# A change to a kernel

A Trainium2 kernel in raw Bass. Each change is traced through the code before it is run; then its result is given, and at the end why.

## The inputs

From the reference program:

~~~python
D_MODEL = 1024
BATCH = 1
SEQ = 512
DEPTH = 1
CHUNK = 64
ROPE_THETA = 10000.0
RMS_EPS = 1e-6
NEG_INF = -1e30
A_HEADS = 8
A_HEAD_DIM = 64
A_WIDTH = A_HEADS * A_HEAD_DIM
IDX_HEADS = 8
IDX_DIM = 64
IDX_ROPE_DIM = 32
TOPK_MAX = 256
SPARSE_Q_BLOCK = 32
B_HEADS = 8
B_NOPE_DIM = 64
B_ROPE_DIM = 32
B_QK_DIM = B_NOPE_DIM + B_ROPE_DIM
B_V_DIM = 64
B_WIDTH = B_HEADS * B_V_DIM
Q_LORA = 384
KV_LORA = 256
DENSE_Q_BLOCK = 128
D_MIX = A_WIDTH + B_WIDTH
IN_SPLITS = (A_WIDTH, A_WIDTH, A_WIDTH, A_WIDTH, IDX_HEADS * IDX_DIM, IDX_DIM, IDX_HEADS,
             Q_LORA, KV_LORA, B_ROPE_DIM, B_WIDTH)
D_IN = 4 * A_WIDTH + IDX_HEADS * IDX_DIM + IDX_DIM + IDX_HEADS + Q_LORA + KV_LORA + B_ROPE_DIM + B_WIDTH
DEPTH_2 = 4
N_MIXERS = 3
BLOCK = 128
N_BUCKETS = 32
MAX_DISTANCE = 128
N_BIAS_CH = 16
DA_HEADS = 8
DA_QK_DIM = 64
DA_V_DIM = 2 * DA_QK_DIM
SB_HEADS = 16
SB_DIM = D_MODEL // SB_HEADS
SW_Q_HEADS = 16
SW_KV_HEADS = 4
SW_DIM = 64
SW_WINDOW = 128
D_FF = 2752
def setup_inputs(seed=0):
    out = dict(first_inputs(seed))
    for name, value in second_inputs(seed + 1).items():
        if name != "x":
            out[name + "_2"] = value
    return out
def setup_inputs(seed=0):
    import zlib
    import numpy as np
    out = dict(_drawn_inputs(seed))
    spreads = {}
    factors = {'norm_gain': 3.956,
     'a_q_norm': 8.0,
     'a_k_norm': 8.0,
     'b_q_latent_norm': 8.0,
     'b_kv_latent_norm': 8.0,
     'b_q_norm': 8.0,
     'b_k_norm': 8.0,
     'sw_sinks_2': 64.0,
     'rel_bias_2': 2.798,
     'attn_norm_2': 8.0,
     'ffn_norm_2': 8.0,
     'da_lambda_2': 8.0,
     'da_subln_2': 8.0,
     'sw_w_qkv_2': 5.435,
     'ffn_conv_b_2': 8.0}
    for name, (base, spread) in spreads.items():
        noise = np.random.default_rng([zlib.crc32(name.encode()), seed]).standard_normal(out[name].shape)
        drawn = base * np.exp(spread * noise) if base else spread * noise
        out[name] = __import__('jax').numpy.asarray(drawn.astype(out[name].dtype))
    for name, factor in factors.items():
        out[name] = (out[name] * factor).astype(out[name].dtype)
    return out
~~~

## The kernel

This version passes the check below. Parts that the changes do not touch are left out, as marked.

~~~python
from contextlib import ExitStack
from itertools import chain as joined
import math
import numpy as np
import concourse.bass as bass
from concourse import mybir
F32 = mybir.dt.float32
F32R = mybir.dt.float32r
ALU = mybir.AluOpType
ACT = mybir.ActivationFunctionType
AX = mybir.AxisListType
P = 128
S = 512
D = 1024
KT = D // P
TT = S // P
# ... lines 17 to 26 left out
N_LAYERS = 4
# ... lines 28 to 30 left out
DOWN_K = (8, 8, 6)
# ... lines 32 to 37 left out
RESULT = (slice(0, 4), slice(4, 6), slice(6, 8))
TOEP = 640
BLOCK_OFF = (0, 128, 384, 768)
PACKED = 1280
BAND_OFF = (0, 128, 384, 640)
CAUSAL_W = [P * (i + 1) for i in range(TT)]
TURN_BASE = (0, 512, 1024, 896)
CAUSAL_TURN = [[(BLOCK_OFF[i] + P * k, TURN_BASE[k] + P * (i - k)) for k in range(i + 1)] for i in range(TT)]
BAND = [(P * max(i - 1, 0), P * min(i + 1, 2)) for i in range(TT)]
# ... lines 47 to 49 left out
MIXER = ("diff", "stick", "window", "diff")
C_NORM0 = 0
C_ATTN = C_NORM0 + KT
C_FFN = C_ATTN + N_LAYERS * KT
C_FINAL = C_FFN + N_LAYERS * KT
# ... lines 55 to 58 left out
N_COLS = C_CONV + N_LAYERS * F_TILES * 8
# ... lines 60 to 68 left out
class Stage:
    def __init__(self, base, totals):
        self.base, self.totals = base, totals
    def at(self, name, k):
        return self.base.get(name, 0) + k
    def after(self, **signals):
        return Stage({**self.base, **{k: self.base.get(k, 0) + v for k, v in signals.items()}}, self.totals)
    def slot(self, name, k, n):
        return (self.base.get(name, 0) + k) % n
# ... lines 78 to 85 left out
def pair_units():
# ... lines 87 to 91 left out
    return {u: n for n, u in enumerate(order)}
# ... lines 93 to 96 left out
GATE_UNITS = {u: n for n, u in enumerate(GATES)}
# ... lines 98 to 101 left out
def some_after(table, unit, first=0):
    done = first + sum(table[:unit])
    return range(done, done + table[unit])
ROOTS = {"q_latent": (0, 0, TT), "q_b": (1, 0, 32), "kv_latent": (2, 32, TT), "k_b": (3, 32, 32),
         "k_a": (4, 0, 32), "q_a": (5, 32, 32)}
TILES = KT
# ... lines 108 to 114 stand in the diff
WINDOW_Q_UNIT = [2, 3] + [t + 4 for t in range(2, TILES)]
WINDOW_V_UNIT = 5
HI_AT = {"diff": {3: (0, 1), 4: (1, 0), 5: (1, 2), 6: (2, 1), 7: (3, 0), 8: (3, 2), 9: (4, 1), 10: (5, 0),
                  11: (5, 2), 12: (6, 1), 13: (7, 0), 14: (8, 0)}}
HI_AT["stick"] = {**HI_AT["diff"], 14: (8, 1)}
HI_AT["window"] = {4: (0, 1), 5: (1, 2), 6: (4, 0), 7: (6, 0), 8: (7, 2)}
def plan_stages():
    def residual(parts):
        return {"piece": 4 * parts, "unit_ready": 8, "unit_taken": 8, "part_used": 4 * (parts - 1),
                "sq_ready": KT, "sq_added": KT - 1, "xh_ready": KT, "xl_ready": KT}
    def last_residual(parts):
        return {"piece": 4 * parts, "unit_ready": 9, "unit_taken": 9, "part_used": 3 * (parts - 1),
                "sq_ready": KT + 1, "sq_added": KT, "gained": KT + 1}
    def linear(pieces, units, **extra):
        return {"piece": pieces, "unit_ready": units, "unit_taken": units, **extra}
    def mix(mixer):
        n = len(PIECES_OF[mixer])
        t = {"piece": n, "pu_ready": 2 * n, "pu_taken": 2 * n, "su_ready": 8 * TILES, "su_taken": 8 * TILES,
             "r_turned": 1, "rtok_ready": 1, "pv_done": TILES, "oh_ready": TILES, "ol_ready": TILES}
# ... lines 134 to 139 stand in the diff
            t.update(absed=16, expabs=16, lned=16, above_ready=16, scanned=64, arg_ready=16)
        else:
            t.update(exped=64, sunk=16, lsum=16, rl_ready=16, normed=64)
# ... lines 143 to 145 left out
    plan = [("first", {"xh_ready": KT, "xl_ready": KT, "sq_ready": KT, "sq_added": KT - 1}),
# ... lines 147 to 154 left out
            ("attn", {"piece": 1, "unit_ready": len(UNITS), "unit_taken": len(UNITS), "gate_ready": 8,
                      "exped": 8 * PAIRS, "rl_ready": 2 * PAIRS,
                      "normed": TT * PAIRS, "normed_1": TT * PAIRS, "turned": 2 * PAIRS, "at_ready": 2 * PAIRS,
                      "pv_done": PAIRS, "o_taken": PAIRS, "oh_ready": PAIRS, "ol_ready": PAIRS}),
            ("w_out", residual(1))]
    for l in range(N_LAYERS):
        plan.append((f"norm_a{l}", norm))
        plan.append((f"mix{l}", mix(MIXER[l])))
        plan += [(f"w_o{l}", residual(1)),
# ... lines 164 to 167 left out
                 (f"down{l}", (last_residual if l == N_LAYERS - 1 else residual)(len(DOWN_K)))]
    plan += [("norm_last", {name: 2 * n for name, n in norm.items()}),
             ("final", {"out_ready": 2 * len(RESULT)})]
    stages, at = {}, {}
    for name, totals in plan:
        stages[name] = Stage(dict(at), totals)
        for k, v in totals.items():
            at[k] = at.get(k, 0) + v
    return stages, piece_ends(stages)
def piece_ends(stages):
    ends = []
    for name, b in stages.items():
        for j in range(b.totals.get("piece", 0)):
            if name.startswith("mix"):
# ... lines 182 to 204 left out
def vector_pieces(stages):
    return [b.at("piece", 3) for name, b in stages.items() if name.startswith("w_o")]
def project_bank(m, unit):
    return m.turn[:, 512 * (unit - 2):512 * (unit - 1)] if unit in (2, 3) else m.ring[unit % 2][:]
def index_banks(m):
    return [m.turn[:, 0:512], m.turn[:, 512:1024], m.turn[:, 1024:1536], m.out[:]]
class Memory:
    def __init__(self, nc, ctx):
# ... lines 213 to 269 left out
        self.ct_h = [self.at(f"ct_h{k}", [P, S], at[0], F32R) for k, at in enumerate(ct_at)]
        self.ct_l = [self.at(f"ct_l{k}", [P, S], at[1], F32R) for k, at in enumerate(ct_at)]
        self.csq = [self.at(f"csq{k}", [P, S], at[2]) for k, at in enumerate(ct_at)]
# ... lines 273 to 297 left out
        self.relu = [[self.at(f"relu{j}{i}", [P, CAUSAL_W[i]], relu_at[j][i - 1]) for i in range(1, TT)]
                     for j in range(2)]
        self.mask = self.at("mask", [P, PACKED], o + 24576)
        assert self.place["xl"] == xh_at + 16384
        self.e_1 = [[self.at(f"e_1{i}{j}", [P, PACKED], xh_at + 10240 * i + 5120 * j) for j in range(2)]
                    for i in range(2)]
        self.at_1 = [self.at(f"at_1{j}", [P, PACKED], xh_at + 20480 + 5120 * j) for j in range(2)]
# ... lines 305 to 307 left out
            self.at(f"o1l{4 + f}", [P, S], o + 49152 + 3072 * f, F32R) for f in range(4)]
        o = base
        self.oh = self.at("oh", [P, KT, S], o, F32R)
        self.ol = self.at("ol", [P, KT, S], o + 16384, F32R)
# ... lines 312 to 320 stand in the diff
        self.z = [self.at(f"z{i}", [P, PACKED], o + 49152 + 5120 * i) for i in range(4)]
        self.sp = [self.at(f"sp{i}", [P, PACKED], o + 69632 + 5120 * i) for i in range(2)]
        self.aT_s = [self.at(f"aT_s{i}", [P, PACKED], o + 79872 + 5120 * i) for i in range(2)]
        self.above = self.at("above", [P, PACKED], o + 90112)
# ... lines 325 to 338 left out
        self.ring = [psum(f"ring{i}", 512) for i in range(4)]
        self.turn = psum("turn", 1536)
# ... lines 341 to 348 left out
    def at(self, name, shape, offset, dt=F32):
        self.place[name] = offset
        return self.nc.alloc_sbuf_tensor_at(name, shape, dt, offset=offset)
# ... lines 352 to 358 left out
def three_passes(pe, out, w_hi, w_lo, x_hi, x_lo, first, last, weights_stationary=True):
# ... lines 360 to 362 left out
    for n, (stationary, moving) in enumerate(passes):
        ins = pe.matmul(out, stationary, moving, start=first and n == 0, stop=last and n == 2)
    return ins
def tensor_program(pe, m, st, plan):
    by_vector = vector_pieces(st)
    def wait_piece(b, k):
        p = b.at("piece", k)
        if p in by_vector:
            pe.wait_ge(m["own_lo"], by_vector.index(p) + 1)
        else:
            pe.wait_ge(m["lo_done"], p - sum(v < p for v in by_vector))
# ... lines 374 to 376 left out
    def feature_group(slot, half, k, x, out):
        w = slice(k * 256 + half * P, k * 256 + (half + 1) * P)
        return three_passes(pe, out, m.whi[slot][:, w], m.wlo[slot][:, w], *x, k == 0, k == KT - 1)
    def first_piece(b, nb, signal):
        wait_piece(b, 0)
        slot = b.slot("piece", 0, SLOTS)
        out = [m.ring[b.slot("unit_ready", half, 4)][:] for half in range(2)]
        for half in range(2):
# ... lines 385 to 391 left out
        for half in range(2):
# ... lines 393 to 399 left out
        for half in range(2):
# ... lines 401 to 413 left out
        for half in range(2):
# ... lines 415 to 425 left out
        for lo, n in ((0, 512), (512, TOEP - 512)):
# ... lines 427 to 478 left out
    def expand_unit(b, n, j, t, lo, cols, width, tiles, sums=iter(()), first=True, last=True):
# ... lines 480 to 516 left out
    def index_pair(k):
        f, i = k // (TT - 1), 1 + k % (TT - 1)
        pe.wait_ge(m["ix_taken"], f + 2)
        for j in range(2):
            part = slice(64 * j, 64 * j + 64)
            pe.matmul(index_bank(INDEX_TURNS + 2 * k + j)[:, 0:CAUSAL_W[i]], m.qip[f][part, i * P:(i + 1) * P],
                      m.kip[part, 0:CAUSAL_W[i]], start=True, stop=True).then_inc(m["ix_ready"], 1)
# ... lines 524 to 573 left out
        for n, unit in enumerate(GATES):
# ... lines 575 to 581 left out
    def attn(b, ob):
# ... lines 583 to 601 left out
        def turn(p, j):
            pe.wait_ge(m["at_ready"], b.at("at_ready", 2 * p + j))
            pe.wait_ge(m[("normed", "normed_1")[j]], b.at(("normed", "normed_1")[j], TT * (p + 1)))
            turn_blocks(m.e_1[p % 2][j], [x for i in range(TT) for x in CAUSAL_TURN[i]]).then_inc(m["turned"], 1)
        def pv(p):
            pe.wait_ge(m["at_ready"], b.at("at_ready", 2 * p + 2))
# ... lines 608 to 615 left out
            ins.then_inc(m["pv_done"], 1)
# ... lines 617 to 657 left out
    def residual(b, xs_of, parts, first=0, groups=4):
        split = "ol_ready" if len(parts) == 1 else "hl_ready"
        tiles = sum(parts)
        for g in range(first, groups):
            for c, nk in enumerate(parts):
# ... lines 663 to 665 left out
                for half in range(2):
# ... lines 667 to 669 left out
                    for k in range(nk):
                        w = slice(k * 256 + half * P, k * 256 + (half + 1) * P)
                        kk = sum(parts[:c]) + k
                        if g == 0 and half == 0:
                            pe.wait_ge(m[split], b.at(split, kk + 1 - tiles))
# ... lines 675 to 684 left out
    def last_features(b, nb):
        def part(unit, c, half, tok):
# ... lines 687 to 690 left out
            for k in range(DOWN_K[c]):
                w = slice(k * 256 + half * P, k * 256 + (half + 1) * P)
                kk = sum(DOWN_K[:c]) + k
# ... lines 694 to 701 left out
        for c in range(len(DOWN_K)):
            wait_piece(b, 3 * len(DOWN_K) + c)
            for _ in part(6, c, 0, slice(0, S)):
# ... lines 705 to 707 left out
        for c in range(len(DOWN_K)):
            for k, _ in enumerate(part(8, c, 1, TOKENS[1])):
# ... lines 710 to 718 left out
    def project(b, mixer, nb):
        yield from first_piece(b, nb, "pu_ready")
        for p, kind in list(enumerate(PIECES_OF[mixer]))[1:]:
# ... lines 722 to 724 left out
            slot = b.slot("piece", p, SLOTS)
            for half in range(2):
                unit = 2 * p + half
                if unit >= 4:
                    pe.wait_ge(m["pu_taken"], b.at("pu_taken", unit - 1 if unit >= 6 else unit - 3))
# ... lines 730 to 744 left out
    def early_out(b, mb, ol):
        def quantum(u, k):
            pe.wait_ge(m["ol_ready"], b.at("ol_ready", k + 1 - KT))
            slot = b.slot("piece", u // 2, SLOTS)
            return feature_group(slot, u % 2, k, (m.oh[:, k, :], ol[:, k, :]), m.ring[u][:])
        for u in range(4):
            if u % 2 == 0:
                wait_piece(b, u // 2)
            if u < 2:
                pe.wait_ge(m["pu_taken"], mb.at("pu_taken", mb.totals["pu_taken"] - 1 + u))
            else:
                pe.wait_ge(m["su_taken"], mb.at("su_taken", mb.totals["su_taken"] - 3 + u))
# ... lines 757 to 765 left out
    def score_pair(b, t, i, qs, ks, lo, n):
        for j in range(2):
            u = 8 * t + 2 * i + j
            if u < 2:
                pe.wait_ge(m["unit_taken"], b.at("unit_taken", 0))
            else:
                pe.wait_ge(m["su_taken"], b.at("su_taken", u - 1))
# ... lines 773 to 778 stand in the diff
        return ins
    class Work:
        def __init__(self, *parts):
            self.quanta, self.done = joined(*parts), 0
# ... lines 783 to 791 left out
    def mix_diff(b, nb, ob):
        work, starts = Work(project(b, "diff", nb), early_out(ob, b, m.ol)), STARTS["diff"]
        def turn(h):
            pe.wait_ge(m["at_ready"], b.at("at_ready", h))
            if h == 0:
                pe.wait_ge(m["pu_taken"], b.at("pu_taken", 4))
# ... lines 798 to 801 left out
        def pv(h):
            pe.wait_ge(m["at_ready"], b.at("at_ready", h + 1))
            pe.wait_ge(m["ov_ready"], b.at("ov_ready", h))
            pe.wait_ge(m["pu_taken"], b.at("pu_taken", V_UNIT[h // 2] + 1))
# ... lines 806 to 821 stand in the diff
                work.fill(2)
            if t >= 1:
                pv(t - 1)
            work.fill(4 if last else 6)
# ... lines 826 to 828 left out
            turn(t)
# ... lines 830 to 834 left out
    def mix_stick(b, nb, ob):
        work, starts = Work(project(b, "stick", nb), early_out(ob, b, m.ol)), STARTS["stick"]
        def turn(h):
            pe.wait_ge(m["arg_ready"], b.at("arg_ready", h + 1))
            pe.wait_ge(m["at_ready"], b.at("at_ready", h))
            if h == 0:
                pe.wait_ge(m["pu_taken"], b.at("pu_taken", 4))
            turn_blocks(m.z[h % 4], [x for i in range(TT) for x in CAUSAL_TURN[i]]).then_inc(m["turned"], 1)
        def pv(h):
            pe.wait_ge(m["at_ready"], b.at("at_ready", 2 * h + 2))
            pe.wait_ge(m["ol_ready"], b.at("ol_ready", h))
            pe.wait_ge(m["pu_taken"], b.at("pu_taken", V_UNIT[h // 2] + 1))
            for kk in range(TT):
                at = TURN_BASE[kk]
                for j in range(2):
                    c = 128 * (h % 2) + 64 * j
                    ins = pe.matmul(m.out[64 * j:64 * j + 64, kk * P:S], m.v[h // 2 % 2][:, kk, c:c + 64],
                                    m.aT_s[j][:, at:at + S - kk * P], start=kk == 0, stop=kk == TT - 1)
            ins.then_inc(m["pv_done"], 1)
        for t in range(TILES + 1):
            if t < TILES:
                work.fill_to(starts[t])
                if t >= SUMS_AHEAD:
                    turn(2 * t - 2)
                pe.wait_ge(m["pu_taken"], b.at("pu_taken", K_UNIT[t] + 1))
                for i in range(TT):
                    score_pair(b, t, i, m.qt[t % 2], m.kt[t % 2], 0, CAUSAL_W[i])
                    work.fill(1)
                work.fill(12 if t >= SUMS_AHEAD else 10)
            if t >= 1:
                if t < SUMS_AHEAD or t == TILES:
                    turn(2 * t - 2)
                    work.fill(6 if t < TILES else 3)
                turn(2 * t - 1)
# ... lines 869 to 871 left out
    def mix_window(b, nb, ob):
        work, starts = Work(project(b, "window", nb), early_out(ob, b, m.ol)), STARTS["window"]
        def turn(h):
            pe.wait_ge(m["at_ready"], b.at("at_ready", h))
            pe.wait_ge(m["normed"], b.at("normed", TT * (h + 1)))
            if h == 0:
                pe.wait_ge(m["pu_taken"], b.at("pu_taken", 4))
            turn_blocks(m.e_w[h % 4], [x for i in range(TT) for x in BAND_TURN[i]]).then_inc(m["turned"], 1)
        def pv(h):
            pe.wait_ge(m["at_ready"], b.at("at_ready", 2 * h + 2))
            pe.wait_ge(m["ol_ready"], b.at("ol_ready", h))
            pe.wait_ge(m["pu_taken"], b.at("pu_taken", WINDOW_V_UNIT + 1))
            for i in range(TT):
                for kk in range(max(i - 1, 0), i + 1):
                    at, c = kk * 256 + (i - kk) * P, 64 * (h // 2)
                    for j in range(2):
                        ins = pe.matmul(m.out[64 * j:64 * j + 64, i * P:(i + 1) * P], m.v_w[:, kk, c:c + 64],
                                        m.at_w[j][:, at:at + P], start=kk == max(i - 1, 0), stop=kk == i)
            ins.then_inc(m["pv_done"], 1)
        for t in range(TILES + 2):
            if t < TILES:
                work.fill_to(starts[t])
                pe.wait_ge(m["pu_taken"], b.at("pu_taken", WINDOW_Q_UNIT[t] + 1))
                for i in range(TT):
                    lo, n = BAND[i]
# ... lines 897 to 902 left out
            if 1 <= t < TILES + 1:
                if t == 1:
                    work.fill(3)
                turn(2 * t - 2)
                work.fill(2)
                turn(2 * t - 1)
                work.fill(2 if t < TILES else 3)
        work.finish()
    def up(b, nb):
# ... lines 912 to 916 left out
        slot, unit = b.slot("piece", LAST, SLOTS), 2 * LAST
        wait_unit_free(b, unit + 1)
        for k in range(KT):
            w = slice(k * P, (k + 1) * P)
# ... lines 921 to 923 left out
    for name in plan:
        b = st[name]
# ... lines 926 to 939 left out
        elif name == "attn":
            attn(b, st["w_out"])
        elif name == "w_out":
            residual(b, lambda k: (m.o1h[(k + 4) % KT][:], m.o1l[(k + 4) % KT][:]), (KT,), 2)
        elif name.startswith("mix"):
            run = {"diff": mix_diff, "stick": mix_stick, "window": mix_window}[MIXER[int(name[-1])]]
            run(b, st[f"norm_a{name[-1]}"], st[f"w_o{name[-1]}"])
        elif name.startswith("w_o"):
            residual(b, lambda k: (m.oh[:, k, :], m.ol[:, k, :]), (KT,), 2)
        elif name.startswith("up"):
            up(b, st[f"norm_f{name[-1]}"])
        elif name.startswith("down"):
            last = name == LAST_DOWN
            residual(b, lambda k: (m.hh[:, k, :], m.hl[:, k, :]), DOWN_K, groups=3 if last else 4)
            if last:
                last_features(b, st["norm_last"])
def pool_program(pool, m, st, n_pieces):
    b = st["attn"]
    by_vector = vector_pieces(st)
    def normalise(p):
        pool.wait_ge(m["rl_ready"], b.at("rl_ready", 2 * p + 2))
        for i in range(TT):
            row = m.e_1[p % 2][1][:, BLOCK_OFF[i]:BLOCK_OFF[i] + CAUSAL_W[i]]
            pool.tensor_scalar(row, row, m.rl[:, p % 2, 1, i:i + 1], None, ALU.mult).then_inc(m["normed_1"], 1)
    def norm_queries(k, half):
        x = (rearranged(m.q_b, "p h t c -> p (h t) c"), rearranged(m.q_a, "p t f (h c) -> p (t f h) c", c=A_DIM))[k]
        part = x[:, 16 * half:16 * half + 16]
# ... lines 967 to 972 stand in the diff
        if p == b.at("piece", 3):
            for pair in range(PAIRS):
                normalise(pair)
        if p in by_vector:
# ... lines 977 to 979 left out
        for q in range(4):
            part = slice(512 * q, 512 * q + 512)
            ins = pool.tensor_tensor(m.wlo[slot][:, part], m.raw[slot][:, part], m.whi[slot][:, part].bitcast(F32),
                                     ALU.subtract)
# ... lines 984 to 989 stand in the diff
        sp.dma_start(m.h[:, 2 * q:2 * q + 2, :], d["x"][:, 2 * q:2 * q + 2, :]).then_inc(m[f"x_landed{q}"], 16)
        sp.dma_start(m.raw[0][:, 512 * q:512 * q + 512],
                     d["pieces"][0][:, 512 * q:512 * q + 512]).then_inc(m[f"first_landed{q}"], 16)
# ... lines 993 to 1013 left out
def scalar_program(act, m, d, st, plan, n_pieces, out):
    def split_hi(b, j):
        p = b.at("piece", j)
# ... lines 1017 to 1019 left out
        act.activation(m.whi[p % SLOTS][:], m.raw[p % SLOTS][:], ACT.Copy).then_inc(m["hi_done"], 1)
    def split_x(b, k, gain):
        act.activation(m.xh[:, k, :], m.h[:, k, :], ACT.Copy,
# ... lines 1023 to 1028 left out
    def first(b):
        act.preload_act_table_set("natural_log_exp_and_others")
        act.wait_ge(m["gain_landed"], 16)
        for k in range(KT):
            if k % 2 == 0:
                q = k // 2
                part = slice(512 * q, 512 * q + 512)
                act.wait_ge(m[f"first_landed{q}"], 16)
                act.activation(m.whi[0][:, part], m.raw[0][:, part], ACT.Copy).then_inc(m["first_hi"], 1)
# ... lines 1038 to 1050 left out
        n, at, groups = ROOTS[name]
# ... lines 1052 to 1065 left out
    def latent_tile(b, u, k):
        gain = m.cols[:, C_LATENT + k:C_LATENT + k + 1]
        act.wait_ge(m["unit_ready"], b.at("unit_ready", u + 1))
        unit = m.ring[b.slot("unit_ready", u, 4)]
        act.activation(m.ct_h[k][:], unit[:], ACT.Copy, scale=gain).then_inc(m["ct_hi"], 1)
# ... lines 1071 to 1098 left out
        for u, unit in enumerate((2, 3, 6, 7)):
# ... lines 1100 to 1112 left out
    def expand_q(b):
# ... lines 1114 to 1116 left out
        for n in range(UQ_UNITS):
            j, t = divmod(n, TT)
            act.wait_ge(m["unit_ready"], b.at("unit_ready", n + 1))
            act.activation(m.q_b[:, 4 * j:4 * j + 4, t, :],
                           m.ring[b.slot("unit_ready", n, 4)][:, 0:384].rearrange("p (h c) -> p h c", c=B_QK),
                           ACT.Copy, scale=m.latent_scale[:, 1, t:t + 1]).then_inc(m["unit_taken"], 1)
# ... lines 1123 to 1128 left out
    def expand_kv(b):
# ... lines 1130 to 1132 left out
        for n in range(KV_UNITS):
# ... lines 1134 to 1138 left out
            act.activation(m.v_b[:, t, 256 * half:256 * half + 256].rearrange("p (h c) -> p h c", c=64),
                           unit[:, :, B_NOPE:128], ACT.Copy, scale=scale).then_inc(m["unit_taken"], 1)
# ... lines 1141 to 1193 left out
    def attn(b):
        def exps(p):
            for j, i in pair_scores(p):
                act.wait_ge(m["unit_taken"], b.at("unit_taken", UNITS[("score", p, j, i)] + 1))
                row = m.e_1[p % 2][j][:, BLOCK_OFF[i]:BLOCK_OFF[i] + CAUSAL_W[i]]
                act.activation(row, row, ACT.Exp, bias=m.nmax[:, p % 2, j, i:i + 1], scale=-1.0,
                               accum_out=m.lsum[:, p % 2, j, i:i + 1]).then_inc(m["exped"], 1)
        def take_turned(p, j):
            act.wait_ge(m["turned"], b.at("turned", 2 * p + j + 1))
            if p >= 1:
                act.wait_ge(m["pv_done"], b.at("pv_done", p))
            act.activation(m.at_1[j][:], m.turn[:, 0:PACKED], ACT.Copy).then_inc(m["at_ready"], 1)
        def out_high(p):
            act.wait_ge(m["o_taken"], b.at("o_taken", p + 1))
            act.activation(m.o1h[(p + 4) % 8][:], m.ot[p % 2][:], ACT.Copy).then_inc(m["oh_ready"], 1)
# ... lines 1209 to 1232 left out
    def tile_exps(b, t, i, e, widths, offs):
        for j in range(2):
            act.wait_ge(m["su_taken"], b.at("su_taken", 8 * t + 2 * i + j + 1))
# ... lines 1236 to 1254 stand in the diff
                act.activation(m.oh[:, h, :], m.od[h % 3][:], ACT.Copy, scale=scale).then_inc(m["oh_ready"], 1)
            if t < TILES:
                for i in range(TT):
                    tile_exps(b, t, i, lambda j: m.e[t % 2][j], CAUSAL_W, BLOCK_OFF)
                if t + 2 < TILES:
                    load_bias(t + 2)
            hi_at(b, "diff", t, 1)
            if 1 <= t < TILES + 1:
                h = t - 1
                act.wait_ge(m["o_taken"], b.at("o_taken", h + 1))
                if h >= 2:
# ... lines 1266 to 1277 stand in the diff
    def mix_stick(b):
        act.dma_start(m.strict[:], d["strict"]).then_inc(m["strict_landed"], 16)
        split_hi(b, 2)
        def softplus(h):
            t, j = divmod(h, 2)
            sp = m.sp[j][:]
            act.wait_ge(m["su_taken"], b.at("su_taken", 8 * t + 7 + j))
# ... lines 1285 to 1291 left out
        def above_zero(h):
            act.wait_ge(m["su_taken"], b.at("su_taken", 8 * (h // 2) + 7 + h % 2))
            act.wait_ge(m["scanned"], b.at("scanned", TT * h))
            act.activation(m.above[:], m.z[h % 4][:], ACT.Relu).then_inc(m["above_ready"], 1)
        def weights(h):
            act.wait_ge(m["turned"], b.at("turned", h + 1))
            if h >= 2:
                act.wait_ge(m["pv_done"], b.at("pv_done", h // 2))
            act.activation(m.aT_s[h % 2][:], m.turn[:, 0:PACKED], ACT.Exp).then_inc(m["at_ready"], 1)
        for t in range(TILES + 1):
            hi_at(b, "stick", t, 0)
# ... lines 1303 to 1311 left out
            hi_at(b, "stick", t, 1)
# ... lines 1313 to 1320 left out
            hi_at(b, "stick", t, 2)
    def mix_window(b):
# ... lines 1323 to 1328 left out
        def weights(h):
            act.wait_ge(m["turned"], b.at("turned", h + 1))
            if h >= 2:
                act.wait_ge(m["pv_done"], b.at("pv_done", h // 2))
            act.activation(m.at_w[h % 2][:], m.turn[:, 0:896], ACT.Copy).then_inc(m["at_ready"], 1)
# ... lines 1334 to 1368 left out
        for half, tok in enumerate(TOKENS):
# ... lines 1370 to 1419 left out
def vector_program(dve, m, st, plan):
# ... lines 1421 to 1428 left out
    by_vector = vector_pieces(st)
# ... lines 1430 to 1432 left out
    def split_lo(b, k, gain):
        dve.wait_ge(m["xh_ready"], b.at("xh_ready", k + 1))
        dve.scalar_tensor_tensor(m.xl[:, k, :], m.h[:, k, :], m.cols[:, gain + k:gain + k + 1],
                                 m.xh[:, k, :].bitcast(F32), ALU.mult, ALU.subtract).then_inc(m["xl_ready"], 1)
# ... lines 1437 to 1447 left out
    def first(b):
        dve.memset(m.ones[:], 1.0).then_inc(m["set_up"], 1)
        for k in range(KT):
            if k % 2 == 0:
                part = slice(256 * k, 256 * k + 512)
                dve.wait_ge(m["first_hi"], k // 2 + 1)
                dve.tensor_tensor(m.wlo[0][:, part], m.raw[0][:, part], m.whi[0][:, part].bitcast(F32),
                                  ALU.subtract).then_inc(m["first_lo"], 1)
# ... lines 1456 to 1462 left out
    def bias_diagonals():
        dve.wait_ge(m["diag_made"], 1)
        dve.tensor_scalar(m.diag[:, 0:S], m.turn[0:N_CH, 0:S], -1.0, None, ALU.mult).then_inc(m["diag_ready"], 1)
# ... lines 1466 to 1501 left out
        n, at, groups = ROOTS[name]
# ... lines 1503 to 1509 left out
        n, at, groups = ROOTS[name]
# ... lines 1511 to 1526 left out
        for table, at in zip(tables, gains):
# ... lines 1528 to 1532 left out
    def latent_low(b, u, k):
        dve.wait_ge(m["ct_hi"], {4: 2, 2: 4, 3: 6, 0: 8, 1: 10}[k])
        dve.scalar_tensor_tensor(m.ct_l[k][:], ring(b, u)[:], m.cols[:, C_LATENT + k:C_LATENT + k + 1],
                                 m.ct_h[k][:].bitcast(F32), ALU.mult, ALU.subtract).then_inc(m["unit_taken"], 1)
# ... lines 1537 to 1539 left out
        dve.tensor_copy(m.misc_f[0:MISC, :], m.ring[1][0:MISC, :]).then_inc(m["unit_taken"], 1)
# ... lines 1541 to 1575 left out
        at = ROOTS[name][1]
# ... lines 1577 to 1656 left out
        dve.tensor_tensor(m.gate[:, (u + 4) % 8, :], ring(b, unit)[:], m.r[:], ALU.mult).then_inc(m["unit_taken"], 1)
    def gates(b):
        dve.wait_ge(m["unit_taken"], b.at("unit_taken", 0))
        for n, unit in enumerate(GATES):
# ... lines 1661 to 1676 left out
    def pick_round(t):
# ... lines 1678 to 1682 left out
        for i in range(1, TT):
            own.done(dve.match_replace(m.mask[:, BLOCK_OFF[i]:BLOCK_OFF[i] + CAUSAL_W[i]], m.w8[:, i - 1, :],
                                       left[i - 1], PICKED))
    def make_mask():
        own.settle()
        own.done(dve.tensor_copy(m.mask[:, 0:P], m.chunk[:, 3 * P:S]))
        own.done(dve.tensor_scalar(m.mask[:, P:PACKED], m.mask[:, P:PACKED], PICKED / 2, BIG, ALU.is_gt, ALU.mult))
        own.settle()
    def attn(b):
        def scores(p):
            for j, i in pair_scores(p):
                if p >= 2:
                    dve.wait_ge(m["turned"], b.at("turned", 2 * p - 2 if p >= PAIRS_B else 2 * (p - 2) + j + 1))
                k, n = UNITS[("score", p, j, i)], CAUSAL_W[i]
                bias = m.chunk[:, 3 * P - P * i:S] if p < PAIRS_B else m.mask[:, BLOCK_OFF[i]:BLOCK_OFF[i] + n]
                wait_unit(b, k)
                dve.tensor_tensor_reduce(m.e_1[p % 2][j][:, BLOCK_OFF[i]:BLOCK_OFF[i] + n], ring(b, k)[:, 0:n],
                                         bias, 1.0, 3e38, ALU.add, ALU.min,
                                         m.nmax[:, p % 2, j, i:i + 1]).then_inc(m["unit_taken"], 1)
        def take_reciprocal(p, j):
            last = max(n for n, u in enumerate(pair_scores(p)) if u[0] == j)
            dve.wait_ge(m["exped"], b.at("exped", 8 * p + last + 1))
            dve.reciprocal(m.rl[:, p % 2, j, :], m.lsum[:, p % 2, j, :]).then_inc(m["rl_ready"], 1)
        def normalise(p):
            dve.wait_ge(m["rl_ready"], b.at("rl_ready", 2 * p + 1))
            for i in range(TT):
                row = m.e_1[p % 2][0][:, BLOCK_OFF[i]:BLOCK_OFF[i] + CAUSAL_W[i]]
# ... lines 1710 to 1713 left out
        def gate(p):
            dve.wait_ge(m["pv_done"], b.at("pv_done", p + 1))
            dve.tensor_tensor(m.ot[p % 2][:], m.out[:], m.gate[:, (p + 4) % 8, :], ALU.mult).then_inc(m["o_taken"], 1)
        def low(p):
            f = (p + 4) % 8
            dve.wait_ge(m["oh_ready"], b.at("oh_ready", p + 1))
            dve.tensor_tensor(m.o1l[f][:], m.ot[p % 2][:], m.o1h[f][:].bitcast(F32),
                              ALU.subtract).then_inc(m["ol_ready"], 1)
# ... lines 1722 to 1747 left out
    def take_v(b, unit, v, half):
        dve.wait_ge(m["pu_ready"], b.at("pu_ready", unit + 1))
        dve.tensor_tensor(v[:, 2 * half:2 * half + 2, :], project_bank(m, unit).rearrange("p (t c) -> p t c", t=2),
                          rtok_spread(half, 256), ALU.mult).then_inc(m["pu_taken"], 1)
    def take_feature(b, unit, dst, factor):
# ... lines 1753 to 1759 stand in the diff
        if n == 4 and g == 0:
            take_rtok(b)
# ... lines 1762 to 1767 stand in the diff
    def mix_diff(b, layer):
        slot = MIXER[:layer].count("diff")
# ... lines 1770 to 1777 stand in the diff
                if t >= 2:
                    dve.wait_ge(m["turned"], b.at("turned", t - 1))
                for i in range(TT):
                    for j in range(2):
                        u, n = 8 * t + 2 * i + j, CAUSAL_W[i]
                        dve.wait_ge(m["su_ready"], b.at("su_ready", u + 1))
                        dve.tensor_tensor_reduce(block(t, j, i), m.ring[2 + j][:, 0:n],
# ... lines 1785 to 1792 stand in the diff
                if h >= 3:
                    dve.wait_ge(m["ol_ready"], b.at("ol_ready", h - 2))
                dve.tensor_copy(m.od[h % 3][:], m.out[:]).then_inc(m["o_taken"], 1)
            if 2 <= t:
                h = t - 2
                dve.wait_ge(m["oh_ready"], b.at("oh_ready", h + 1))
                dve.scalar_tensor_tensor(m.ol[:, h, :], m.od[h % 3][:], scale, m.oh[:, h, :].bitcast(F32), ALU.mult,
                                         ALU.subtract).then_inc(m["ol_ready"], 1)
            if t < TILES:
                dve.wait_ge(m["exped"], b.at("exped", 8 * t + 8))
                dve.reciprocal(m.rl[:, t % 2, :, :], m.lsum[:, t % 2, :, :]).then_inc(m["rl_ready"], 1)
                dve.wait_ge(m["rl_ready"], b.at("rl_ready", t + 1))
                dve.tensor_scalar(m.c1[:], m.rl[:, t % 2, 1, :], m.neg_lam[:, slot:slot + 1], None,
                                  ALU.mult).then_inc(m["c1_ready"], 1)
                dve.wait_ge(m["c1_ready"], b.at("c1_ready", t + 1))
# ... lines 1808 to 1814 stand in the diff
                                             block(t, 1, i), ALU.mult, ALU.add).then_inc(m["normed"], 1)
            if 1 <= t < TILES + 1:
                h = t - 1
                dve.wait_ge(m["osum_done"], b.at("osum_done", h + 1))
                if h >= 2:
                    dve.wait_ge(m["on_ready"], b.at("on_ready", h - 1))
                dve.tensor_scalar(m.ov[h % 2][:], m.out[:], 1.0 / P, EPS, ALU.mult,
                                  ALU.add).then_inc(m["ov_ready"], 1)
                dve.wait_ge(m["ors_ready"], b.at("ors_ready", h + 1))
# ... lines 1824 to 1830 stand in the diff
    def mix_stick(b):
        take_qk_v(b, 0, 0.125)
        take_qk_v(b, 1, 0.125)
        dve.wait_ge(m["strict_landed"], 16)
        def sums(h):
# ... lines 1836 to 1838 left out
            for i in range(TT):
                at = slice(BLOCK_OFF[i], BLOCK_OFF[i] + CAUSAL_W[i])
# ... lines 1841 to 1843 left out
            dve.tensor_tensor(z[:], z[:], sp[:], ALU.subtract).then_inc(m["arg_ready"], 1)
        for t in range(TILES + 2):
            if SUMS_AHEAD <= t < TILES + 1:
                sums(2 * t - 2)
            if t < TILES:
                if t >= 2:
                    dve.wait_ge(m["turned"], b.at("turned", 2 * t - 2))
                for i in range(TT):
                    for j in range(2):
                        u, n = 8 * t + 2 * i + j, CAUSAL_W[i]
                        dve.wait_ge(m["su_ready"], b.at("su_ready", u + 1))
                        dve.tensor_tensor(m.z[(2 * t + j) % 4][:, BLOCK_OFF[i]:BLOCK_OFF[i] + n], m.ring[2 + j][:, 0:n],
                                          m.strict[:, S - n:S], ALU.add).then_inc(m["su_taken"], 1)
                if t == TILES - 1:
                    take_qk_v(b, 3 * t + 1, 0.125)
                take_qk_v(b, 3 * t + 2, 0.125)
# ... lines 1860 to 1867 left out
            if t < TILES:
                take_qk_v(b, 3 * t + 3, 0.125)
            if t < TILES - 2:
                take_qk_v(b, 3 * t + 4, 0.125)
    def mix_window(b):
        def take(unit):
# ... lines 1874 to 1879 left out
            elif unit >= 2:
                take_feature(b, unit, m.qt[unit % 2], -0.125)
            else:
                dve.wait_ge(m["pu_ready"], b.at("pu_ready", unit + 1))
                for g in range(2):
                    src = slice(64 * g, 64 * g + 64)
# ... lines 1886 to 1891 left out
                ins.then_inc(m["pu_taken"], 1)
# ... lines 1893 to 1905 left out
        for unit in range(3):
            take(unit)
        dve.wait_ge(m["wbias_landed"], 64)
        for t in range(TILES + 2):
            if t < TILES:
                if t >= 2:
                    dve.wait_ge(m["turned"], b.at("turned", 2 * t - 2))
                for i in range(TT):
                    for j in range(2):
                        u, (lo, n) = 8 * t + 2 * i + j, BAND[i]
                        dve.wait_ge(m["su_ready"], b.at("su_ready", u + 1))
                        dve.tensor_tensor_reduce(m.e_w[2 * (t % 2) + j][:, BAND_OFF[i]:BAND_OFF[i] + n],
                                                 m.ring[2 + j][:, 0:n], m.wbias[:, 2 * t + j, 256 - n:256], 1.0,
                                                 m.neg_sinks[:, 2 * t + j:2 * t + j + 1], ALU.add, ALU.min,
                                                 m.nmax[:, t % 2, j, i:i + 1]).then_inc(m["su_taken"], 1)
# ... lines 1921 to 1934 left out
    def piece_low(p):
        slot = p % SLOTS
        dve.wait_ge(m["hi_done"], p)
        dve.tensor_tensor(m.wlo[slot][:], m.raw[slot][:], m.whi[slot][:].bitcast(F32),
                          ALU.subtract).then_inc(m["own_lo"], 1)
# ... lines 1940 to 1943 left out
            dve.tensor_tensor(m.h[:, k, :], ring(b, k)[:], m.h[:, k, :], ALU.add).then_inc(m["unit_taken"], 1)
# ... lines 1945 to 1948 left out
        for half, tok in enumerate(TOKENS):
# ... lines 1950 to 1975 left out
                dve.tensor_tensor(m.h[:, k, :], ring(b, k)[:], m.h[:, k, :], ALU.add).then_inc(m["unit_taken"], 1)
# ... lines 1977 to 1984 left out
        signal, before = (("tap1", "tap2"), ("tap0", "tap1"))[shift - 1]
# ... lines 1986 to 1988 left out
    def up(b, layer):
        for t in range(UP_PIECES):
# ... lines 1991 to 1999 left out
                dve.tensor_tensor(m.u[g][:], ring(b, 2 * t + g)[:], m.r[:], ALU.mult).then_inc(m["unit_taken"], 1)
# ... lines 2001 to 2012 left out
            dve.tensor_tensor(m.hl[:, t, :], y[:], m.hh[:, t, :].bitcast(F32), ALU.subtract).then_inc(m["hl_ready"], 1)
    def last_up(b, taps):
        n, low, high = 2 * LAST, slice(0, HALF), slice(HALF, P)
        dve.wait_ge(m["unit_ready"], b.at("unit_ready", n + 2))
        dve.tensor_tensor(m.u[0][:], ring(b, n)[:], m.r[:], ALU.mult).then_inc(m["unit_taken"], 2)
# ... lines 2018 to 2029 left out
        dve.tensor_tensor(m.hh[high, LAST, :], y, m.hh[low, LAST, :].bitcast(F32),
                          ALU.subtract).then_inc(m["hl_ready"], 1)
# ... lines 2032 to 2101 left out
def piece(w):
    k, n = w.shape
    kt = -(-k // P)
# ... lines 2105 to 2182 left out
    half = dims // 2
# ... lines 2184 to 2198 left out
    before = (i[None] < i[:, None]).astype(np.float32)
# ... lines 2200 to 2220 left out
~~~

## The check

Each version is built for the chip and then run in the instruction-level simulator with its race detector on. The run must end, and the outputs must be finite and agree with the reference within bounds. A version can fail by a data race, a semaphore race, a deadlock, NaN or inf, wrong values, a read of memory that it has not written, or a refusal by the build. The simulator fills memory that was never written with NaN and refuses most reads of bytes that still belong to an earlier tile.

## Change 1, to the kernel above

~~~diff
--- before.py
+++ after.py
@@ -108,7 +108,7 @@
 QK_V = ("qk", "qk", "v") * 4
 PIECES_OF = {"diff": QK_V, "stick": QK_V, "window": ("k", "q", "v", "q", "q", "q")}
 SUMS_AHEAD = 2
-STARTS = {"diff": (24, 47, 70, 92, 115, 139, 163, 184), "stick": (24, 46, 68, 91, 115, 139, 163, 181),
+STARTS = {"diff": (30, 50, 72, 95, 119, 141, 166, 185), "stick": (24, 46, 68, 91, 115, 139, 163, 181),
           "window": (30, 44, 60, 68, 76, 84, 92, 100)}
 K_UNIT = [6 * (t // 2) + 2 * (t % 2) + 1 for t in range(TILES)]
 V_UNIT = [6 * g + 5 for g in range(TILES // 2)]
@@ -134,6 +134,7 @@
         heads = TILES if mixer == "diff" else 2 * TILES
         t.update({"turned": heads, "at_ready": heads})
         if mixer == "diff":
+            t.update(q_high=16, q_low=16, k_high=16, k_low=16, q_doubled=8 * 32)
             t.update(exped=64, rl_ready=8, c1_ready=8, e1_scaled=32, normed=32, o_taken=8, osq_ready=8, osum_done=8,
                      ov_ready=8, oln_ready=8, ors_ready=8, on_ready=8)
         elif mixer == "stick":
@@ -312,9 +313,11 @@
         self.qt = [self.at(f"qt{i}", [P, S], o + 32768 + 2048 * i) for i in range(2)]
         self.kt = [self.at(f"kt{i}", [P, S], o + 36864 + 2048 * i) for i in range(2)]
         self.v = [self.at(f"v{i}", [P, TT, 256], o + 40960 + 4096 * i) for i in range(2)]
-        self.e = [[self.at(f"e{i}{j}", [P, PACKED], o + 49152 + 10240 * i + 5120 * j) for j in range(2)]
-                  for i in range(2)]
-        self.aT = [self.at(f"aT{i}", [P, PACKED], o + 69632 + 5120 * i) for i in range(2)]
+        e_1 = self.at("e1", [P, PACKED], o + 59392)
+        self.e = [[self.at(f"e{i}0", [P, PACKED], o + 49152 + 5120 * i), e_1] for i in range(2)]
+        self.aT = self.at("aT", [P, PACKED], o + 64512)
+        self.q2 = self.at("q2", [P, 2, 2, S], o + 69632, F32R)
+        self.k2 = [self.at(f"k2{j}", [P, S], o + 14336 + 16384 * j, F32R) for j in range(2)]
         self.toep = [self.at(f"toep{i}", [P, 2, S], o + 79872 + 4096 * i) for i in range(2)]
         self.ov = [self.at(f"ov{i}", [P, S], o + 88064 + 2048 * i) for i in range(2)]
         self.od = [self.at(f"od{i}", [P, S], o + 92160 + 2048 * i) for i in range(3)]
@@ -773,6 +776,16 @@
             part = slice(64 * j, 64 * j + 64)
             pe.matmul(m.ring[2 + j][:, 0:n], qs[part, i * P:(i + 1) * P], ks[part, lo:lo + n],
                       start=True, stop=True).then_inc(m["su_ready"], 1)
+    def stacked_pair(b, t, i, lo, n):
+        for j in range(2):
+            u = 8 * t + 2 * i + j
+            if u < 2:
+                pe.wait_ge(m["unit_taken"], b.at("unit_taken", 0))
+            else:
+                pe.wait_ge(m["su_taken"], b.at("su_taken", u - 1))
+            out, keys = m.ring[2 + j][:, 0:n], m.k2[j][:, lo:lo + n]
+            pe.matmul(out, m.q2[:, j, 0, i * P:(i + 1) * P], keys, start=True, stop=False)
+            pe.matmul(out, m.q2[:, j, 1, i * P:(i + 1) * P], keys, start=False, stop=True).then_inc(m["su_ready"], 1)
     def turn_blocks(src, places):
         for at, to in places:
             ins = pe.transpose(m.turn[:, to:to + P], src[:, at:at + P], m.ident[:])
@@ -806,16 +819,17 @@
             for kk in range(TT):
                 at = TURN_BASE[kk]
                 ins = pe.matmul(m.out[:, kk * P:S], m.v[h // 2 % 2][:, kk, P * (h % 2):P * (h % 2) + P],
-                                m.aT[h % 2][:, at:at + S - kk * P], start=kk == 0, stop=kk == TT - 1)
+                                m.aT[:, at:at + S - kk * P], start=kk == 0, stop=kk == TT - 1)
             ins.then_inc(m["pv_done"], 1)
         def squares(h):
             pe.wait_ge(m["osq_ready"], b.at("osq_ready", h + 1))
             pe.matmul(m.out[:], m.ones[:], m.sq[:, h % 2, :], start=True, stop=True).then_inc(m["osum_done"], 1)
         for t in range(TILES):
             work.fill_to(starts[t])
-            pe.wait_ge(m["pu_taken"], b.at("pu_taken", K_UNIT[t] + 1))
+            pe.wait_ge(m["q_doubled"], b.at("q_doubled", 32 * t + 32))
+            pe.wait_ge(m["k_low"], b.at("k_low", 2 * t + 2))
             for i in range(TT):
-                score_pair(b, t, i, m.qt[t % 2], m.kt[t % 2], 0, CAUSAL_W[i])
+                stacked_pair(b, t, i, 0, CAUSAL_W[i])
                 work.fill(2)
             last = t == TILES - 1
             if last:
@@ -967,6 +981,18 @@
         pool.wait_ge(m["q_rotated"], k + 1)
         pool.tensor_tensor(part, part, m.q_norm[:, k, 16 * half:16 * half + 16].unsqueeze(2).broadcast_to(
             [P, 16, part.shape[2]]), ALU.mult).then_inc(m["q_normed"], 1)
+    def queries_low(b, t):
+        pool.wait_ge(m["q_high"], b.at("q_high", 2 * t + 2))
+        for j in range(2):
+            half = slice(64 * j, 64 * j + 64)
+            if j:
+                pool.wait_ge(m["q_low"], b.at("q_low", 2 * t + 1))
+            pool.tensor_tensor(m.q2[half, j, 1, :], m.qt[t % 2][half, :], m.q2[half, j, 0, :].bitcast(F32),
+                               ALU.subtract).then_inc(m["q_low"], 1)
+    queries = {}
+    for l in range(N_LAYERS):
+        mb, at = st[f"mix{l}"], {"diff": (1, 3, 5, 6, 8, 9, 11, 12)}.get(MIXER[l], ())
+        queries.update({mb.at("piece", j): (mb, t) for t, j in enumerate(at)})
     between = {st["heads"].at("piece", 1): [(0, 0)], st["heads"].at("piece", 2): [(0, 1)],
                b.at("piece", 0): [(1, 0), (1, 1)]}
     for p in range(1, n_pieces):
@@ -984,6 +1010,11 @@
         ins.then_inc(m["lo_done"], 1)
         for k, half in between.get(p, ()):
             norm_queries(k, half)
+        if p in queries:
+            mb, t = queries[p]
+            pool.wait_ge(m["lo_done"], p - sum(v < p for v in by_vector))
+            queries_low(mb, t)
+            pool.wait_ge(m["q_low"], mb.at("q_low", 2 * t + 2))
 def sync_program(sp, m, d, ends, finish):
     sp.dma_start(m.cols[:, 0:KT], d["cols"][:, 0:KT]).then_inc(m["gain_landed"], 16)
     for q in range(4):
@@ -1236,19 +1267,38 @@
             row = e(j)[:, offs[i]:offs[i] + widths[i]]
             act.activation(row, row, ACT.Exp, bias=m.nmax[:, t % 2, j, i:i + 1], scale=-1.0,
                            accum_out=m.lsum[:, t % 2, j, i:i + 1]).then_inc(m["exped"], 1)
+    def queries_high(b, t):
+        act.wait_ge(m["pu_taken"], b.at("pu_taken", K_UNIT[t]))
+        for j in range(2):
+            half = slice(64 * j, 64 * j + 64)
+            act.activation(m.q2[half, j, 0, :], m.qt[t % 2][half, :], ACT.Copy).then_inc(m["q_high"], 1)
+    def keys_high(b, t):
+        act.wait_ge(m["pu_taken"], b.at("pu_taken", K_UNIT[t] + 1))
+        for j in range(2):
+            half = slice(64 * j, 64 * j + 64)
+            act.activation(m.k2[j][half, :], m.kt[t % 2][half, :], ACT.Copy).then_inc(m["k_high"], 1)
+    def double_queries(b, t):
+        act.wait_ge(m["q_low"], b.at("q_low", 2 * t + 2))
+        for j in range(2):
+            half, other = slice(64 * j, 64 * j + 64), slice(64 - 64 * j, 128 - 64 * j)
+            act.dma_start(m.q2[other, j, :, :].bitcast(F32),
+                          m.q2[half, j, :, :].bitcast(F32)).then_inc(m["q_doubled"], 16)
     def mix_diff(b, layer):
         scale = 1.0 - lambda_init(layer)
         act.wait_ge(m["bias_stored"], 32)
         load_bias(0)
         load_bias(1)
+        queries_high(b, 0)
+        keys_high(b, 0)
         split_hi(b, 2)
+        double_queries(b, 0)
         for t in range(TILES + 2):
             hi_at(b, "diff", t, 0)
             if 1 <= t < TILES + 1:
                 act.wait_ge(m["turned"], b.at("turned", t))
-                if t >= 3:
-                    act.wait_ge(m["pv_done"], b.at("pv_done", t - 2))
-                act.activation(m.aT[(t - 1) % 2][:], m.turn[:, 0:PACKED], ACT.Copy).then_inc(m["at_ready"], 1)
+                if t >= 2:
+                    act.wait_ge(m["pv_done"], b.at("pv_done", t - 1))
+                act.activation(m.aT[:], m.turn[:, 0:PACKED], ACT.Copy).then_inc(m["at_ready"], 1)
             if 2 <= t:
                 h = t - 2
                 act.wait_ge(m["on_ready"], b.at("on_ready", h + 1))
@@ -1266,12 +1316,17 @@
                     act.wait_ge(m["osum_done"], b.at("osum_done", h - 1))
                 act.activation(m.sq[:, h % 2, :], m.od[h % 3][:], ACT.Square).then_inc(m["osq_ready"], 1)
             hi_at(b, "diff", t, 2)
+            if t + 1 < TILES:
+                queries_high(b, t + 1)
             if 1 <= t < TILES + 1:
                 h = t - 1
                 act.wait_ge(m["ov_ready"], b.at("ov_ready", h + 1))
                 act.activation(m.ov[h % 2][:], m.ov[h % 2][:], ACT.Ln).then_inc(m["oln_ready"], 1)
                 act.wait_ge(m["oln_ready"], b.at("oln_ready", h + 1))
                 act.activation(m.ov[h % 2][:], m.ov[h % 2][:], ACT.Exp, scale=-0.5).then_inc(m["ors_ready"], 1)
+            if t + 1 < TILES:
+                keys_high(b, t + 1)
+                double_queries(b, t + 1)
     def take_out(b, t):
         act.wait_ge(m["pv_done"], b.at("pv_done", t + 1))
         act.activation(m.oh[:, t, :], m.out[:], ACT.Copy).then_inc(m["oh_ready"], 1)
@@ -1753,7 +1808,13 @@
         dve.wait_ge(m["pu_ready"], b.at("pu_ready", unit + 1))
         dve.scalar_tensor_tensor(dst[:], project_bank(m, unit), factor, m.r[:], ALU.mult,
                                  ALU.mult).then_inc(m["pu_taken"], 1)
-    def take_qk_v(b, unit, factor):
+    def keys_low(b, t):
+        dve.wait_ge(m["k_high"], b.at("k_high", 2 * t + 2))
+        for j in range(2):
+            half, other = slice(64 * j, 64 * j + 64), slice(64 - 64 * j, 128 - 64 * j)
+            dve.tensor_tensor(m.k2[j][other, :], m.kt[t % 2][half, :], m.k2[j][half, :].bitcast(F32),
+                              ALU.subtract).then_inc(m["k_low"], 1)
+    def take_qk_v(b, unit, factor, stacked=False):
         g, n = divmod(unit, 6)
         if unit >= TILES * 3:
             return
@@ -1762,6 +1823,8 @@
         if n >= 4:
             take_v(b, unit, m.v[g % 2], n - 4)
         elif n % 2 == 0:
+            if stacked and g >= 1:
+                dve.wait_ge(m["q_low"], b.at("q_low", 4 * g + n - 2))
             take_feature(b, unit, m.qt[n // 2], factor)
         else:
             take_feature(b, unit, m.kt[n // 2], 1.0)
@@ -1770,8 +1833,9 @@
         scale = 1.0 - lambda_init(layer)
         def block(t, j, i):
             return m.e[t % 2][j][:, BLOCK_OFF[i]:BLOCK_OFF[i] + CAUSAL_W[i]]
-        take_qk_v(b, 0, -0.125)
-        take_qk_v(b, 1, -0.125)
+        take_qk_v(b, 0, -0.125, True)
+        take_qk_v(b, 1, -0.125, True)
+        keys_low(b, 0)
         for t in range(TILES + 2):
             if t < TILES:
                 dve.wait_ge(m[f"toep{t % 2}"], 16 * (4 * slot + t // 2 + 1))
@@ -1785,8 +1849,8 @@
                                                  m.toep[t % 2][:, j, 3 * P - P * i:S], 1.0, 3e38, ALU.add, ALU.min,
                                                  m.nmax[:, t % 2, j, i:i + 1]).then_inc(m["su_taken"], 1)
                 if t == TILES - 1:
-                    take_qk_v(b, 3 * t + 1, -0.125)
-                take_qk_v(b, 3 * t + 2, -0.125)
+                    take_qk_v(b, 3 * t + 1, -0.125, True)
+                take_qk_v(b, 3 * t + 2, -0.125, True)
             if 1 <= t < TILES + 1:
                 h = t - 1
                 dve.wait_ge(m["pv_done"], b.at("pv_done", h + 1))
@@ -1808,7 +1872,7 @@
                 for i in range(TT):
                     dve.tensor_scalar(block(t, 1, i), block(t, 1, i), m.c1[:, i:i + 1], None,
                                       ALU.mult).then_inc(m["e1_scaled"], 1)
-                take_qk_v(b, 3 * t + 3, -0.125)
+                take_qk_v(b, 3 * t + 3, -0.125, True)
                 for i in range(TT):
                     dve.wait_ge(m["e1_scaled"], b.at("e1_scaled", TT * t + i + 1))
                     dve.scalar_tensor_tensor(block(t, 0, i), block(t, 0, i), m.rl[:, t % 2, 0, i:i + 1],
@@ -1824,7 +1888,9 @@
                 dve.scalar_tensor_tensor(m.od[h % 3][:], m.od[h % 3][:], m.cols[:, C_SUBLN + slot:C_SUBLN + slot + 1],
                                          m.ov[h % 2][:], ALU.mult, ALU.mult).then_inc(m["on_ready"], 1)
             if t < TILES - 2:
-                take_qk_v(b, 3 * t + 4, -0.125)
+                take_qk_v(b, 3 * t + 4, -0.125, True)
+            if t + 1 < TILES:
+                keys_low(b, t + 1)
     def take_low(b, t):
         dve.wait_ge(m["oh_ready"], b.at("oh_ready", t + 1))
         dve.tensor_tensor(m.ol[:, t, :], m.out[:], m.oh[:, t, :].bitcast(F32), ALU.subtract).then_inc(m["ol_ready"], 1)
~~~

### Trace

1. Hunks in order.
- STARTS["diff"]: new quanta counts, last 184→185.
- plan_stages: five new names; q_doubled totals 8*32.
- Memory: one `e_1` at o+59392, one `aT` at o+64512, `q2` at o+69632, `k2` at o+14336 and o+30720.
- Tensor: `stacked_pair`, ring[2+j], new waits on q_doubled and k_low.
- Pool: `queries_low` after chosen pieces.
- Scalar: `queries_high`, `keys_high`, `double_queries`, aT wait moved.
- Vector: `keys_low`, a q_low wait in `take_qk_v`.

2. Addresses. e00 49152, e10 54272, e1 59392 to 64512, aT to 69632, q2 4*512*4 = 8192 bytes to 77824; toep begins at 79872. No overlap. k2[0] is oh tile 7 (14336 to 16384) and k2[1] is ol tile 7 (16384+14336 = 30720). Tile 7 is written with h=7 at t=9, after scores(7) through the at_ready, pv_done and on_ready chain, so late data does not meet keys. At entry, keys_high(0) waits for pu_taken of unit 1, so the previous stages have finished. Other aliases may sit in left-out lines.

3. Arithmetic. For j=0, q2 partitions 0–63 hold q_hi in plane 0 and q_lo in plane 1; the DMA copies both to 64–127. k2[0] holds k_hi on 0–63 and k_lo on 64–127. The two matmuls sum (q_hi+q_lo)(k_hi+k_lo), first with start, second with stop, in one bank. j=1 mirrors it. This is the right product, about as exact as the other split passes.

4. Operand legality. `keys_low` reads kt[half] and k2[half], both starting at the same partition, and writes the other half; the Trainium skill warns only about two SBUF inputs in different quadrants. `queries_low` keeps all operands on one half, in SBUF, on GpSimd. The DMA views both sides as F32, so no cast is asked of the scalar queue.

5. DMA semaphore. Tile t posts 16 twice; the consumer waits for 32t+32. Can tile t+1's DMA be in flight before that wait passes? It is issued after exps(t), which wait for `su_taken` 8t+8, hence after scores(t), hence after the wait. The full count is demanded each time, which is the Trainium skill's condition for landed data.

6. WAR on q2. queries_high(t+1) follows exps(t) on ScalarE, so all scores(t) matmuls and both DMAs are over. The DMA's source is ordered by q_low 2t+2, which Pool raises only after q_high 2t+2. WAR on k2 is closed by the same su_taken.

7. WAR on qt and kt. Unit 6 (g=1, n=0) waits q_low 4+0-2 = 2, tile 0's count; unit 8 waits 4, tile 1's; unit 20 waits 12, tile 5's. Each is two tiles back on the same buffer. kt: unit 7 overwrites kt[0] in iteration 1, after keys_low(0), whose k_low preceded scores(0) and their su_ready.

8. Single e_1. Vector writes e_1 for t+1 only after su_ready of scores(t+1); the tensor queue reaches those after turn(t), which needs tile t's normed result. Reads are over. Single aT: iteration t waits pv_done t-1, meaning pv(t-2), the last reader. pv(t-2) is in tensor iteration t-1, so no cycle.

9. Vector and scalar cycle. In iteration 0 keys_high(1) needs pu_taken 4: unit 3 is taken at 3t+3. In iteration 1 keys_high(2) needs 8: unit 7 is taken at 3t+4, just before keys_low(2). In iteration 6, 22: unit 21 at 3t+3. queries_high precedes Ln; it needs at worst unit 3t+3, taken before `ov_ready`. All close.

10. Pool stalls. at = (1,3,5,6,8,9,11,12). Pool blocks after piece 5 until q_high(2), late in scalar iteration 1; hi 5 is at (1,2), just before. Tile 6 uses piece 11, hi at (5,2), and tile 7 piece 12, hi at (6,1); both precede their queries_high. Piece 12 is w_o's piece 0, inside n_pieces. Does the tensor queue need a later piece earlier? start 72 needs piece 4, 95 piece 5, 119 piece 7 (Pool free after queries_low(3)), 166 piece 10. All are delivered.

11. Unit banks, taking eight quanta per unit, as the spacing of the old starts suggests. From unit 6 on, unit u waits for unit u-2 to be taken. Tile 1: 50 plus three fills of 2 reaches 56, where unit 7 waits for unit 5, taken after the scores; the last score was already issued. Tile 3: 95 to 103 takes unit 11's last quantum and then unit 12, which needs unit 10, taken at the end of iteration 2. Tile 4: 119 to 127, unit 15 needs unit 13, taken at the end of iteration 3. Tile 6: 166 to 174, unit 21 needs unit 19. Tile 7: 185 to 193; quantum 192 is early_out's first, after the last score, and its pu_taken 23 comes from the vector's unit 22.

12. Tile 7 goes on: fill(2) to 195, pv(6), fill(4) to 199. Quantum 198 is early_out's seventh. If it were u=0, k=6, it would need ol_ready of h=6, which comes in vector iteration 8, after squares(6), issued later than this fill: a deadlock. With 184 it would be k=5, safe. Is the order plain k=0..7? Stick says not: 181+4+12 = 197, and iteration 8 does turn(14) then fill(3), to at least 200, which in plain order would reach k=7 before turn(15) and hang the passing version. So the left-out lines 757 to 765 defer the last k values; a helper `quantum(u, k)` fits two loops. Where the deferral starts is not printed. At 6 the seventh quantum is u=1, k=0, which needs only unit 23 taken.

13. Weighing. No printed line gives an unordered access or a wrong value. The riskiest new access is the DMA doubling of q2, closed by `pe.wait_ge(m["q_doubled"], b.at("q_doubled", 32 * t + 32))`. The one possible fault is a deadlock at the last tile from start 185, resting on unseen lines; a deferral from k=6 matches the helper and the lag of ol. The forecast is a pass, with deadlock as the main alternative.

Verdict before the run: it passes the check (chance of passing: 70 in 100).

### Result

The version passed the check. It also gave the right result on a Trainium2 chip.

## Why change 1 passed

A near version failed with a data race:

~~~text
RaceCondition: Serialization hazard (Pool instruction with Q7 core 4 reading SBUF partitions 64-79 then Pool instruction with Q7 core 0 reading SBUF partitions 64-79): the earlier instruction is Pool instruction #129 and engine Pool is only synchronized with Pool instructions through #125 when the current instruction issues; two Q7 cores both reading, or both writing, the same 16 SBUF partitions at the same time can corrupt data and hang the Pool engine (seen on trn2 hardware). Make the Pool engine wait for the earlier instruction's completion before it issues the current one.
Earlier instruction:
[cut]
~~~

From that version to this one:

~~~diff
--- before.py
+++ after.py
@@ -109,5 +109,5 @@
 PIECES_OF = {"diff": QK_V, "stick": QK_V, "window": ("k", "q", "v", "q", "q", "q")}
 SUMS_AHEAD = 2
-STARTS = {"diff": (32, 52, 73, 94, 118, 141, 165, 185), "stick": (24, 46, 68, 91, 115, 139, 163, 181),
+STARTS = {"diff": (30, 50, 72, 95, 119, 141, 166, 185), "stick": (24, 46, 68, 91, 115, 139, 163, 181),
           "window": (30, 44, 60, 68, 76, 84, 92, 100)}
 K_UNIT = [6 * (t // 2) + 2 * (t % 2) + 1 for t in range(TILES)]
@@ -986,4 +986,6 @@
         for j in range(2):
             half = slice(64 * j, 64 * j + 64)
+            if j:
+                pool.wait_ge(m["q_low"], b.at("q_low", 2 * t + 1))
             pool.tensor_tensor(m.q2[half, j, 1, :], m.qt[t % 2][half, :], m.q2[half, j, 0, :].bitcast(F32),
                                ALU.subtract).then_inc(m["q_low"], 1)
@@ -1010,5 +1012,8 @@
             norm_queries(k, half)
         if p in queries:
-            queries_low(*queries[p])
+            mb, t = queries[p]
+            pool.wait_ge(m["lo_done"], p - sum(v < p for v in by_vector))
+            queries_low(mb, t)
+            pool.wait_ge(m["q_low"], mb.at("q_low", 2 * t + 2))
 def sync_program(sp, m, d, ends, finish):
     sp.dma_start(m.cols[:, 0:KT], d["cols"][:, 0:KT]).then_inc(m["gain_landed"], 16)
~~~

The easiest break is on Pool, in `queries_low`. For j=1, `half` is partitions 64–127, and a Pool instruction's Q7 cores count from its operand's start partition, so core 0 serves 64–79. The piece subtraction on `m.wlo[slot][:, part]`, `m.raw` and `m.whi` starts at partition 0, so there core 4 serves 64–79. The Trainium skill's GPSIMD page says consecutive Pool instructions are no barrier between Q7 cores; the message adds the deciding rule, that two cores must not both read or both write the same 16 partitions at once.

The near version lacked the waits and met exactly this: core 4, then core 0, on 64–79. Its other difference, `STARTS`, is used in the printed code by the tensor queue alone. The later instruction is the j=1 subtraction, the only printed Pool compute instruction that starts at partition 64. Core 4 on 64–79 makes instruction #129 a full-height one, likely the last quarter of the piece subtraction.

Here `pool.wait_ge(m["lo_done"], p - sum(v < p for v in by_vector))` makes Pool wait for that last quarter first. The count leaves out Vector's pieces, as `wait_piece` does. The closing `pool.wait_ge(m["q_low"], mb.at("q_low", 2 * t + 2))` guards the reverse order, j=1 before the next piece. The `if j:` wait orders j=1 after j=0; those two touch different partitions, and no run shows that wait alone to be needed (not run).

The trace in hindsight. The outcome was reached without the main risk: step 4 accepts `queries_low` on legality alone and no step asks which Q7 core serves which partitions, so the new `lo_done` and `q_low` waits on Pool were never weighed. Step 13 named the q2 doubling as riskiest instead. Steps 5 to 11 carried the forecast. Step 8 leans on the left-out wait of `turn(h)` for `normed`, step 11 on an inferred eight quanta per unit, and step 12 guesses at the left-out end of `early_out`. Recounted, 185+8+2+4 = 199 and quantum 198 is the seventh after 192, as written. The pass settles that start 185 does not deadlock; it does not show which k is deferred.

To carry over. When a change adds a Pool instruction on a partition sub-range beside full-height Pool instructions, map Q7 cores from each operand's start partition, and check for a completion wait on both sides wherever two cores meet the same 16 partitions.
